# A change to a kernel

A Trainium2 kernel in Tile for eight cores. Each change is traced through the code before it is run; then its result is given, and at the end why.

## The inputs

From the reference program:

~~~python
D_MODEL = 1024
BATCH = 1
SEQ = 512
DEPTH = 1
DEC_BATCH = 1
DEC_SEQ = 512
PAST_LEN = 128
D_RNN = 1280
LRU_BLOCKS = 16
LRU_BW = D_RNN // LRU_BLOCKS
LRU_C = 8.0
LRU_CONV = 4
ATT_GROUPS = ((128, 1), (512, 4), (2048, 16))
N_GROUPS = len(ATT_GROUPS)
HEADS_PER_GROUP = 8
HEAD_DIM = 64
ATT_COLS = N_GROUPS * HEADS_PER_GROUP * HEAD_DIM
ATT_OUT = HEADS_PER_GROUP * HEAD_DIM
ROT_DIM = HEAD_DIM // 4
ROPE_THETA = 500000.0
D_FF = 3 * D_MODEL
FFN_CONV = 3
EPS = 1e-6
NEG = -1e30
IN_COLS = 2 * D_RNN + 3 * ATT_COLS + 2 * D_MODEL
kernel_name = 'hybrid_rglru_dilated_attn_encoder'
_drawn_inputs = setup_float32
def setup_float32(seed: int = 0) -> dict:
    key = jax.random.key(0)
    ks = jax.random.split(key, 24)
    f32 = jnp.float32
    nrm = lambda k, s, sc: jax.random.normal(k, s, f32) * sc
    u = jax.random.uniform(ks[9], (DEPTH, 2, D_RNN), f32, minval=0.9, maxval=0.999)
    a0 = u ** (1.0 / LRU_C)
    lam = jnp.log(a0) - jnp.log1p(-a0)
    return {
        'x_prompt': nrm(ks[0], (BATCH, SEQ, D_MODEL), 1.0),
        'x_sample': nrm(ks[1], (DEC_BATCH, DEC_SEQ, D_MODEL), 1.0),
        'norm1_g': 1.0 + nrm(ks[2], (DEPTH, D_MODEL), 0.02),
        'w_in': nrm(ks[3], (DEPTH, D_MODEL, IN_COLS), D_MODEL ** -0.5),
        'lru_conv_w': nrm(ks[4], (DEPTH, LRU_CONV, D_RNN), LRU_CONV ** -0.5),
        'lru_conv_b': nrm(ks[5], (DEPTH, D_RNN), 0.02),
        'lru_wa': nrm(ks[6], (DEPTH, 2, LRU_BLOCKS, LRU_BW, LRU_BW), LRU_BW ** -0.5),
        'lru_ba': nrm(ks[7], (DEPTH, 2, D_RNN), 0.02),
        'lru_wx': nrm(ks[8], (DEPTH, 2, LRU_BLOCKS, LRU_BW, LRU_BW), LRU_BW ** -0.5),
        'lru_bx': nrm(ks[10], (DEPTH, 2, D_RNN), 0.02),
        'lru_lambda': lam,
        'w_lru_out': nrm(ks[11], (DEPTH, D_RNN, D_MODEL), D_RNN ** -0.5),
        'q_norm_g': 1.0 + nrm(ks[12], (DEPTH, N_GROUPS, HEAD_DIM), 0.02),
        'k_norm_g': 1.0 + nrm(ks[13], (DEPTH, N_GROUPS, HEAD_DIM), 0.02),
        'w_att_out': nrm(ks[14], (DEPTH, ATT_OUT, D_MODEL), ATT_OUT ** -0.5),
        'w_o': nrm(ks[15], (DEPTH, D_MODEL, D_MODEL), D_MODEL ** -0.5),
        'norm2_g': 1.0 + nrm(ks[16], (DEPTH, D_MODEL), 0.02),
        'w_up': nrm(ks[17], (DEPTH, D_MODEL, 2 * D_FF), D_MODEL ** -0.5),
        'ffn_conv_w': nrm(ks[18], (DEPTH, FFN_CONV, D_FF), FFN_CONV ** -0.5),
        'ffn_conv_b': nrm(ks[19], (DEPTH, D_FF), 0.02),
        'w_down': nrm(ks[20], (DEPTH, D_FF, D_MODEL), D_FF ** -0.5),
    }
def setup_float32(seed=0):
    import zlib
    import numpy as np
    out = dict(_drawn_inputs(seed))
    spreads = {}
    factors = {'norm1_g': 5.418,
     'lru_ba': 21.409,
     'lru_bx': 8.0,
     'q_norm_g': 8.0,
     'k_norm_g': 8.0,
     'norm2_g': 14.489,
     'ffn_conv_b': 21.005}
    for name, (base, spread) in spreads.items():
        noise = np.random.default_rng([zlib.crc32(name.encode()), seed]).standard_normal(out[name].shape)
        drawn = base * np.exp(spread * noise) if base else spread * noise
        out[name] = __import__('jax').numpy.asarray(drawn.astype(out[name].dtype))
    for name, factor in factors.items():
        out[name] = (out[name] * factor).astype(out[name].dtype)
    return out
def setup_inputs():
    return {k: jnp.asarray(v).astype(jnp.bfloat16) for k, v in setup_float32(0).items()}
~~~

## The kernel

This version passes the check below.

~~~python
import contextlib
import ml_dtypes
import numpy as np
import concourse.bass as bass
import concourse.tile as tile
from concourse import mybir
from concourse.kernels.custom_comms.operand import DstId, remote_transfer
from concourse.libnrt import PhysicalAddress, logical_to_physical_core_id
from concourse.replica_groups import get_dma_mask_from_physical
BF = mybir.dt.bfloat16
F32 = mybir.dt.float32
I32 = mybir.dt.int32
ACT = mybir.ActivationFunctionType
ALU = mybir.AluOpType
AX = mybir.AxisListType
D = 1024
S = 512
DR = 1280
W = 130
NEG = -1e30
NQ = 4
CQ = 1024 // NQ
EPS = 1e-6
def input_shard_spec():
    return {}
def _consts():
    bf = ml_dtypes.bfloat16
    ident = np.eye(128, dtype=np.float32)
    mask = np.zeros((128, 4, 512), np.float32)
    for t in range(4):
        for m in range(128):
            r, i = divmod(m, 32)
            q = 128 * t + 4 * i + r
            key = 128 * t - 64 + np.arange(256)
            mask[m, t, :256] = np.where((key >= 0) & (key < S) & (np.abs(q - key) <= 64), 0, NEG)
            j = np.arange(128)
            mask[m, t, 256:384] = np.where(np.abs(32 * t + i - j) <= 64, 0, NEG)
            mask[m, t, 384:512] = np.where((32 * t + i - j) % 4 == 0, 0, NEG)
    res = np.zeros((128, W), np.float32)
    res[np.arange(128), np.arange(128) + 1] = 2.0
    edge = np.zeros((128, W), np.float32)
    edge[[0, 2], 0] = 2.0
    edge[[1, 3], W - 1] = 2.0
    pos = np.arange(S, dtype=np.float64)
    inv = 500000.0 ** (-np.arange(0, 16, 2, dtype=np.float64) / 16)
    ang = (pos[:, None] * inv[None, :]).reshape(4, 128, 8).transpose(1, 0, 2)
    cos = np.concatenate([np.cos(ang)] * 2, -1).astype(np.float32)
    sin = np.concatenate([-np.sin(ang), np.sin(ang)], -1).astype(np.float32)
    packed = np.concatenate([ident, res, edge, mask.reshape(128, -1)], 1).astype(bf)
    trig = np.stack([cos, sin], 1).reshape(128, 128).astype(np.float32)
    return packed, trig
def _split_engines(src, dsts):
    free = [get_dma_mask_from_physical(src, d) for d in dsts]
    left, masks = 0xFFFF, [0] * len(dsts)
    per = 16 // len(dsts)
    for i in sorted(range(len(dsts)), key=lambda k: bin(free[k]).count("1")):
        mine = [e for e in range(16) if (free[i] & left) >> e & 1][:per]
        assert len(mine) == per
        masks[i] = sum(1 << e for e in mine)
        left &= ~masks[i]
    return masks
def _place(arm):
    rank = arm.logical % 8
    first = arm.logical - rank
    phys = [logical_to_physical_core_id(first + r, arm.node_id_4, trn_type="TRN2") for r in range(8)]
    return rank, phys
def kernel(tc, ins, outs):
    nc = tc.nc
    es = contextlib.ExitStack()
    with es:
        _body(tc, nc, ins, outs, es)
def _body(tc, nc, ins, outs, es):
    packed_np, trig_np = _consts()
    packed_d = nc.inline_tensor(packed_np, name="k_packed")
    trig_d = nc.inline_tensor(trig_np, name="k_trig")
    def ids(engine):
        p = engine.partition_id()
        return p, p % 4
    sp_pid, sp_j = ids(nc.sync)
    po_pid, po_j = ids(nc.gpsimd)
    ac_pid, ac_j = ids(nc.scalar)
    ve_pid, ve_j = ids(nc.vector)
    batch = {"a": ac_pid // 4, "v": ve_pid // 4, "p": po_pid // 4}
    xp, xs = ins["x_prompt"][0], ins["x_sample"][0]
    w_in = ins["w_in"][0].rearrange("(k p) c -> p k c", p=128)
    w_up = ins["w_up"][0].rearrange("(k p) c -> p k c", p=128)
    w_o = ins["w_o"][0].rearrange("(k p) c -> p k c", p=128)
    w_dn = ins["w_down"][0].rearrange("(f p) c -> p f c", p=128)
    cst = es.enter_context(tc.sbuf_pool(name="cst", bufs=1))
    wpool = es.enter_context(tc.sbuf_pool(name="wpool", bufs=16))
    xch = es.enter_context(tc.sbuf_pool(name="xch", bufs=1))
    ps = es.enter_context(tc.psum_pool(name="ps", bufs=1))
    def bank(tag, bufs, shape, dt=F32):
        return ps.tile(shape, dt, tag=tag, bufs=bufs, name=tag)
    ident_t = cst.tile([128, 128], BF, name="ident_t")
    ident = ident_t[:]
    packed = cst.tile([128, 2 * W + 2048], BF, name="packed")
    resid = packed[:, 0:W]
    edge = packed[:, W : 2 * W]
    masks = packed[:, 2 * W :].rearrange("p (t c) -> p t c", t=4)
    trig = cst.tile([128, 2, 4, 16], F32, name="trig")
    ones = cst.tile([128, 128], BF, name="ones")
    p64 = cst.tile([61, 64], BF, name="p64")
    p128 = cst.tile([104, 128], BF, name="p128")
    p8 = cst.tile([8, 128], BF, name="p8")
    pg = cst.tile([128, 8], F32, name="pg")
    pl = cst.tile([128, 5, 3], F32, name="pl")
    pb = cst.tile([128, 3, 5], F32, name="pb")
    sp = cst.tile([128, 5], F32, name="sp")
    spa = cst.tile([128, 5], F32, name="spa")
    spw = cst.tile([128, 5], F32, name="spw")
    ii = cst.tile([128, 64], BF, name="ii")
    gs = cst.tile([128, 3], F32, name="gs")
    pc = cst.tile([128, 104], F32, name="pc")
    xh4 = cst.tile([4, D], BF, name="xh4")
    epst = cst.tile([128, 1], F32, name="epst")
    xo = cst.tile([128, 8, W], BF, name="xo")
    xown = cst.tile([128, D], BF, name="xown")
    stgL = xch.tile([128, 4, 2, W], BF, name="stgL")
    stgM = xch.tile([64, 4, W], BF, name="stgM")
    stgA = xch.tile([128, 4, W], BF, name="stgA")
    rcvL = xch.tile([128, 4, 2, W], BF, name="rcvL")
    rcvM = xch.tile([128, 2, W], BF, name="rcvM")
    tg = xch.tile([128, 2, 8, W], BF, name="tg")
    rcvA = xch.tile([128, 4, W], BF, name="rcvA")
    yall = nc.dram_tensor("yall", [NQ, 8, 128, D // NQ], BF)
    ny = []
    ccs = contextlib.ExitStack()
    cc = ccs.enter_context(
        tc.collective(replica_groups=[list(range(8))], shared_outs=[rcvL[:], rcvM[:], rcvA[:], yall[:]], sems=2 + NQ)
    )
    p1 = contextlib.ExitStack()
    pa = contextlib.ExitStack()
    pha = pa.enter_context(tc.sbuf_pool(name="pha", bufs=1, side="right"))
    ph1 = p1.enter_context(tc.sbuf_pool(name="ph1", bufs=1))
    tmp = p1.enter_context(tc.sbuf_pool(name="tmp", bufs=2))
    X = ph1.tile([128, 4, 2, D], BF, tag="X", name="X")
    xnT = pha.tile([128, 8, 640], BF, name="xnT")
    def wtile():
        return wpool.tile([128, 3072], BF, tag="w", name="w")
    def ld(dst, src):
        return nc.sync.dma_start(out=dst, in_=src)
    P, V, A, T = nc.gpsimd, nc.vector, nc.scalar, nc.tensor
    wab = ph1.tile([128, 3, 2, 640], BF, tag="wab", name="wab")
    tc.keep_in_program_order(V.memset(epst[:], EPS))
    tc.keep_in_program_order(V.memset(ones[:], 1.0))
    warm = bank("S", 2, [128, 512])
    for _ in range(48):
        T.matmul(warm[:, 0:128], ones[:], ones[:], start=True, stop=True)
    dummy = cst.tile([128, 1], F32, name="dummy")
    A.activation(dummy[:], epst[:], ACT.Sqrt)
    tc.keep_in_program_order(V.memset(wab[:].rearrange("p a b c -> p (a b c)"), 0.0))
    V.memset(xh4[:], 0.0)
    P.dma_start(out=ident, in_=packed_d[:, 0:128])
    P.dma_start(out=p8[:], in_=ins["norm1_g"][0].rearrange("(r c) -> r c", c=128))
    for t in range(4):
        for b, src in ((0, xp), (1, xs)):
            c = (sp_pid < 4) if b == 0 else (ac_pid >= 4)
            (nc.sync, A)[b].dma_start(out=X[:, t, b, :], in_=src[128 * t : 128 * t + 128, :], cond=c)
    o320 = po_j * 320
    P.dma_start(
        out=p64[0:20, :],
        in_=ins["lru_conv_w"][0][:, bass.ds(o320, 320)].rearrange("v (b c) -> v b c", c=64),
    )
    P.dma_start(out=p64[20:25, :], in_=ins["lru_conv_b"][0][bass.ds(o320, 320)].rearrange("(b c) -> b c", c=64))
    for i, nm in enumerate(("lru_ba", "lru_bx", "lru_lambda")):
        P.dma_start(
            out=p64[25 + 10 * i : 35 + 10 * i, :],
            in_=ins[nm][0][:, bass.ds(o320, 320)].rearrange("v (b c) -> v b c", c=64),
        )
    P.dma_start(out=p64[55:58, :], in_=ins["q_norm_g"][0])
    P.dma_start(out=p64[58:61, :], in_=ins["k_norm_g"][0])
    wl = [wtile()[:, 0:2560].rearrange("p (k c) -> p k c", k=4) for _ in range(2)]
    for h in range(2):
        ks = slice(4 * h, 4 * h + 4)
        ld(wl[h][:, :, 0:320], w_in[:, ks, bass.ds(sp_j * 320, 320)])
        ld(wl[h][:, :, 320:384], w_in[:, ks, bass.ds(sp_j * 320 + (DR + 256), 64)])
        ld(wl[h][:, :, 384:640], w_in[:, ks, bass.ds(sp_j * 320 + DR, 256)])
    wab_loads = []
    for wi, nm in enumerate(("lru_wa", "lru_wx")):
        for b in range(4):
            for r0, r1 in ((0, 80), (0, 48), (0, 80), (0, 16))[b : b + 1] + {1: ((48, 80),), 3: ((16, 80),)}.get(b, ()):
                for c0, c1 in (((0, 80),), ((0, 80),), ((0, 80),), ((0, 16), (16, 80)))[b]:
                    g, c = 80 * b + r0, 80 * b + c0
                    if c < 256:
                        dst = wab[:, g // 128, wi, 0:512].rearrange("p (d c) -> p d c", d=2)[:, :, c : c + c1 - c0]
                    else:
                        dst = wab[:, g // 128, wi, 512:640].rearrange("p (d c) -> p d c", d=2)
                    wab_loads.append(
                        (
                            dst[g % 128 : g % 128 + r1 - r0],
                            ins[nm][0][:, bass.ds(sp_j * 4 + b, 1), r0:r1, c0:c1].rearrange("d o r c -> r (d o) c"),
                        )
                    )
    grow = pha.tile([128, 2, 3, 2, 16], F32, name="grow")
    growb = pha.tile([128, 2, 3, 16], BF, name="growb")
    for i, nm in enumerate(("q_norm_g", "k_norm_g")):
        P.dma_start(out=growb[:, i], in_=ins[nm][0][None, :, 0:16].to_broadcast([128, 3, 16]))
    P.dma_start(out=trig[:], in_=trig_d[:, :].rearrange("p (a t c) -> p a t c", a=2, t=4))
    P.dma_start(out=packed[:], in_=packed_d[:, 128:])
    wqk = [wtile()[:].rearrange("p (k c) -> p k c", k=4) for _ in range(2)]
    for h in range(2):
        for i in range(6):
            ld(
                wqk[h][:, :, 128 * i : 128 * i + 128],
                w_in[:, 4 * h : 4 * h + 4, bass.ds(sp_j * 128 + (2 * DR + 512 * i), 128)],
            )
            for _ in range(2):
                if wab_loads:
                    ld(*wab_loads.pop(0))
    wv = wtile()[:].rearrange("p (k c) -> p k c", k=8)
    for i in range(3):
        ld(wv[:, :, 128 * i : 128 * i + 128], w_in[:, :, bass.ds(sp_j * 128 + (2 * DR + 512 * (i + 6)), 128)])
    GB = [(0, 3), (3, 3), (6, 2)]
    wg = []
    for b0, n in GB:
        for ab in range(2):
            t = wtile()[:].rearrange("p (k c) -> p k c", k=8)
            c0 = 7168 + 1024 * ab + 128 * b0
            ld(t[:, :, 0 : 128 * n], w_in[:, :, c0 : c0 + 128 * n])
            wg.append(t)
    for b, src in ((0, xp), (1, xs)):
        for side in range(2):
            off = (po_j * 128 + 511) % 512 if side == 0 else (po_j * 128 + 128) % 512
            lo, hi = (4 * b + 1, 4 * b + 4) if side == 0 else (4 * b, 4 * b + 3)
            cnd = (po_pid + 8 - lo) % 8 < (hi - lo)
            P.dma_start(out=xh4[2 * b + side : 2 * b + side + 1, :], in_=src[bass.ds(off, 1), :], cond=cnd)
    P.dma_start(out=p128[0:8, :], in_=ins["norm2_g"][0].rearrange("(r c) -> r c", c=128))
    P.dma_start(out=p128[8:80, :], in_=ins["ffn_conv_w"][0].rearrange("j (f c) -> j f c", c=128))
    P.dma_start(out=p128[80:104, :], in_=ins["ffn_conv_b"][0].rearrange("(f c) -> f c", c=128))
    lot = [wtile()[:].rearrange("p (b c) -> p b c", b=3) for _ in range(5)]
    def loa(i):
        return lot[i // 3][:, i % 3, :]
    wlr = ins["w_lru_out"][0]
    for i in range(8):
        r = 320 * (i // 2) + 128 * (i % 2)
        ld(loa(i), wlr[r : r + 128, :])
    for i in range(4):
        r = 320 * i + 256
        ld(loa(8 + i // 2)[64 * (i % 2) : 64 * (i % 2) + 64, :], wlr[r : r + 64, :])
    for i in range(4):
        ld(loa(10 + i), ins["w_att_out"][0][128 * i : 128 * i + 128, :])
    wo = []
    for b0, n in GB:
        t = wtile()[:].rearrange("p (k c) -> p k c", k=8)
        ld(t[:, :, 0 : 128 * n], w_o[:, :, 128 * b0 : 128 * (b0 + n)])
        wo.append(t)
    ffn = [[None] * 3 for _ in range(8)]
    ffn_next = iter([(i, q) for i in range(8) for q in range(3)])
    recent = []
    def load_ffn(n, pool, after=None, paced=False):
        for _ in range(n):
            i, q = next(ffn_next)
            t = pool.tile([128, 3072], BF, tag="w", name="w")
            if q < 2:
                v = t[:].rearrange("p (k c) -> p k c", k=8)
                c0 = 3072 * q + 384 * i
                d = ld(v, w_up[:, :, c0 : c0 + 384])
            else:
                v = t[:].rearrange("p (b c) -> p b c", b=3)
                d = ld(v, w_dn[:, 3 * i : 3 * i + 3, :])
            for dep in (after, recent[-2] if len(recent) > 1 and paced else None):
                if dep is not None:
                    tc.add_manual_dep(
                        d.ins,
                        dep.ins.name,
                        mybir.DependencyInfo(mybir.DependencyClass.Sync, mybir.DependencyReason.DATA),
                        reason="keeps the DMA queue short for the exchanges",
                    )
            after = None
            recent.append(d)
            ffn[i][q] = v
    load_ffn(2, wpool)
    V.memset(stgL[:, 0, :, 0:1], 0.0)
    V.memset(stgL[:, 3, :, 129:130], 0.0)
    V.memset(stgM[:, 0, 0:1], 0.0)
    V.memset(stgM[:, 3, 129:130], 0.0)
    V.memset(stgA[:, 0, 0:1], 0.0)
    V.memset(stgA[:, 3, 129:130], 0.0)
    V.memset(xnT[:, :, 0:64], 0.0)
    V.memset(xnT[:, :, 576:640], 0.0)
    pt0 = bank("tp", 1, [128, 8], BF)
    T.transpose(pt0[:], p8[:], ident[0:8, 0:8])
    V.tensor_copy(pg[:], pt0[:])
    V.tensor_tensor(ii[:], ident[:, 0:64], ident[:, 64:128], ALU.add)
    xns, rss = [], []
    xnB = tmp.tile([128, 5, 512], BF, tag="wsq", bufs=1, name="xnB")
    for t in range(4):
        if t < 2:
            xn = tmp.tile([128, D], BF, tag="a", bufs=2, name="xn")[:]
        else:
            xn = xnB[:, 2 * t - 4 : 2 * t - 2, :].rearrange("p a c -> p (a c)")
        ssq = tmp.tile([128, 1], F32, name="ssq")
        rs = tmp.tile([128, 1], F32, name="rs", bufs=4)
        xa = X[:, t, bass.ds(batch["a"], 1), :].rearrange("p o c -> p (o c)")
        tc.keep_in_program_order(A.activation(xn, xa, ACT.Square, accum_out=ssq[:]))
        tc.keep_in_program_order(A.activation(rs[:], ssq[:], ACT.Sqrt, scale=1.0 / D, bias=epst[:]))
        V.reciprocal(rs[:], rs[:])
        xns.append(xn)
        rss.append(rs)
    for t in range(4):
        xn = xns[t]
        xv = X[:, t, bass.ds(batch["v"], 1), :].rearrange("p o c -> p (o c)")
        V.tensor_scalar(xn, xv, rss[t][:], None, ALU.mult)
        tp = bank(("tp", "g2")[t % 2], 1, [128, 8, 128], BF)
        for k in range(8):
            T.transpose(tp[:, k, :], xn[:, 128 * k : 128 * k + 128], ident)
        cols = slice(64 + 128 * t, 192 + 128 * t)
        nv = 8 if t == 0 else 4
        V.tensor_tensor(
            xnT[:, 0:nv, cols], tp[:, 0:nv], pg[:, 0:nv][:, :, None].to_broadcast([128, nv, 128]), ALU.mult
        )
        for k in range(nv, 8):
            A.activation(xnT[:, k, cols], tp[:, k], ACT.Copy, scale=pg[:, k : k + 1])
    xtT = xnT[:, :, 64:576]
    P.tensor_copy(
        xown[:], X[:, bass.ds(po_j, 1), bass.ds(batch["p"], 1), :].rearrange("p a b c -> p (a b c)")
    )
    pt = bank("tp", 1, [128, 64], BF)
    T.transpose(pt[0:64, 0:61], p64[:], ident[0:61, 0:61])
    T.transpose(pt[64:128, 0:61], p64[:], ident[0:61, 0:61])
    V.memset(pl[:], 0.0)
    ptc = pt[:, 0:25].rearrange("p (v b) -> p v b", b=5)
    V.tensor_copy(pl[0:64], ptc[0:64, :, 0:5:2])
    V.tensor_copy(pl[64:128, :, 0:2], ptc[64:128, :, 1:5:2])
    V.tensor_copy(pl[64:128, :, 2:3], ptc[64:128, :, 4:5])
    ptb = pt[:, 25:55].rearrange("p (k d b) -> p k b d", k=3, d=2)
    for h in range(2):
        hp = slice(64 * h, 64 * h + 64)
        V.tensor_copy(pb[hp, :, 0:4].rearrange("p k (t d) -> p k t d", t=2), ptb[hp, :, h : h + 3 : 2, :])
        V.tensor_copy(pb[hp, :, 4], ptb[hp, :, 4, h])
    qkg = cst.tile([128, 6], F32, name="qkg")
    V.tensor_copy(qkg[:], pt[:, 55:61])
    V.scalar_tensor_tensor(gs[:], qkg[:, 0:3], 0.125, qkg[:, 3:6], ALU.mult, ALU.mult)
    V.memset(gs[0:16, :], 0.125)
    V.memset(gs[64:80, :], 0.125)
    dg = pha.tile([128, 4, 3, 128], BF, name="dg")
    for j in range(4):
        for t in range(2):
            V.tensor_scalar(dg[:, j, t, :], ident, pl[:, j, t : t + 1], None, ALU.mult)
        for h in range(2):
            V.tensor_scalar(
                dg[0:64, j, 2, 64 * h : 64 * h + 64], ident[0:64, 0:64], pl[0:64, j, 2:3], None, ALU.mult
            )
    P.tensor_copy(grow[:, :, :, 0, :], growb[:])
    P.tensor_copy(grow[:, :, :, 1, :], growb[:])
    ropec = pha.tile([128, 4, 12, 16], BF, name="ropec")
    ropes = pha.tile([128, 4, 12, 16], BF, name="ropes")
    g12 = grow[:].rearrange("p a g h c -> p (a g h) c")
    for t in range(4):
        P.tensor_tensor(ropec[:, t], trig[:, 0, t][:, None, :].to_broadcast([128, 12, 16]), g12, ALU.mult)
        P.tensor_tensor(
            ropes[:, t, :, 0:8], trig[:, 1, t, 0:8][:, None, :].to_broadcast([128, 12, 8]), g12[:, :, 8:16], ALU.mult
        )
        P.tensor_tensor(
            ropes[:, t, :, 8:16], trig[:, 1, t, 8:16][:, None, :].to_broadcast([128, 12, 8]), g12[:, :, 0:8], ALU.mult
        )
    P.tensor_copy(xo[:], xnT[:, :, bass.ds(po_j * 128 + 63, W)])
    def proj(lhs, n, parts=1):
        m = bank("mm", 2, [128, 512])
        for h in range(parts):
            cs = slice(512 // parts * h, 512 // parts * (h + 1))
            for k in range(8):
                T.matmul(m[0:n, cs], lhs(k), xtT[:, k, cs], start=k == 0, stop=k == 7)
        return m
    xl = [pha.tile([128, 515], BF, name=f"xl{t}") for t in range(3)]
    xc = [pha.tile([128, 512], BF, name=f"xc{t}") for t in range(3)]
    gt = [ph1.tile([128, 512], BF, name=f"gt{t}") for t in range(3)]
    NP = [128, 128, 64]
    graw = tmp.tile([64, 512], BF, bufs=1, name="graw")
    for t in range(3):
        V.memset(xl[t][:, 0:2], 0.0)
        V.memset(xl[t][:, 514:515], 0.0)
    for t in range(3):
        m = proj(lambda k: wl[k // 4][:, k % 4, 128 * t : 128 * t + 128], 128, 2)
        n = NP[t]
        A.copy(xl[t][0:n, 2:514], m[0:n])
        if t == 0:
            A.activation(sp[:], pb[:, 2, :], ACT.Softplus, scale=-1.0)
            V.tensor_scalar(spa[:], sp[:], -8.0, None, ALU.mult)
            V.tensor_scalar(spw[:], sp[:], 4.0, None, ALU.mult)
        if t == 2:
            A.copy(graw[:], m[64:128])
    for t in range(3):
        n = NP[t]
        m = bank("mm", 2, [128, 512])
        for j in range(4):
            T.matmul(m[:], dg[0:n, j, t, :], xl[t][0:n, j : j + 512], start=j == 0, stop=j == 3)
        A.activation(xc[t][:], m[:], ACT.Identity, bias=pl[:, 4, t : t + 1])
    QS = [(0, 0), (0, 1), (1, 0), (1, 1), (2, 0)]
    pairs = {0: (0, 1), 1: (0, 1, 2), 2: (1, 2)}
    wsq = tmp.tile([128, 5, 512], BF, tag="wsq", bufs=1, name="wsq")
    shared = ph1.tile([128, 4096], F32, tag="X", name="shared")
    ra_ = shared[:, 0:2560].rearrange("p (q c) -> p q c", q=5)
    raws = shared[:, 2560:4096].bitcast(BF).rearrange("p (t a c) -> p t a c", t=4, c=64)
    rr, vv = [], []
    for q, (t, d) in enumerate(QS):
        col = 256 * d + 128 * t if t < 2 else 512
        for wi in range(2):
            m = bank("mm", 2, [128, 512])
            src = pairs[t]
            for i, ti in enumerate(src):
                kk = NP[ti]
                T.matmul(
                    m[:], wab[0:kk, ti, wi, col : col + 128], xc[ti][0:kk], start=i == 0, stop=i == len(src) - 1
                )
            z = ra_[:, q] if wi == 0 else tmp.tile([128, 512], BF, tag="v", bufs=5, name="z")[:]
            tc.keep_in_program_order(A.activation(z, m[:], ACT.Sigmoid, bias=pb[:, wi, q : q + 1]))
            (rr, vv)[wi].append(z)
        P.tensor_tensor(vv[q], vv[q], xc[t][:], ALU.mult)
        tc.keep_in_program_order(A.activation(wsq[:, q], rr[q], ACT.Tanh, scale=spw[:, q : q + 1]))
    def send(pieces, sem):
        for arm in tc.SwitchCoreId([mybir.EngineType.Pool], n=256):
            rank, phys = _place(arm)
            j, g4 = rank % 4, rank - rank % 4
            peers = phys[g4 : g4 + 4]
            masks = _split_engines(arm.pa.phys, peers)
            transfers = []
            for d in range(4):
                pa = PhysicalAddress.from_phys(peers[d])
                engines = [e for e in range(16) if masks[d] >> e & 1]
                for src, dst, ne in pieces(j, d):
                    mine, engines = engines[:ne], engines[ne:]
                    transfers.append(
                        remote_transfer(
                            dst_ids=[DstId(rid=pa.rid, pnc=pa.pnc)],
                            dma_engine_mask=sum(1 << e for e in mine),
                            remote_sem=sem.sem,
                            src=src,
                            dst=dst,
                        )
                    )
            cc.remote_dma_fused(transfers)
    qkv = ph1.tile([128, 3840], BF, tag="wab", name="qkv")
    QT = qkv[:, 0:1536].rearrange("p (g c) -> p g c", g=3)
    KT = qkv[:, 1536:2560].rearrange("p (g c) -> p g c", g=2)
    V12 = qkv[:, 2560:3584].rearrange("p (r c) -> p r c", r=4)
    K0 = ph1.tile([128, 640], BF, name="K0")
    V0 = ph1.tile([128, 5, 128], BF, name="V0")
    V.memset(K0[:, 0:64], 0.0)
    V.memset(K0[:, 576:640], 0.0)
    ss = tmp.tile([128, 4, 12], F32, bufs=1, name="ss")
    yq = tmp.tile([128, 4, 12], F32, bufs=1, name="yq")
    def qk_proj(t):
        raw = raws[:, t]
        sqq = pha.tile([128, 12, 64], BF, tag="sqq", bufs=1, name="sqq")
        for qk in range(2):
            m = bank("S", 2, [128, 512])
            for k in range(8):
                T.matmul(
                    m[:, 0:384],
                    xtT[:, k, 128 * t : 128 * t + 128],
                    wqk[k // 4][:, k % 4, 384 * qk : 384 * qk + 384],
                    start=k == 0,
                    stop=k == 7,
                )
            rw = raw[:, 6 * qk : 6 * qk + 6]
            V.tensor_copy(rw, m[:, 0:384].rearrange("p (a c) -> p a c", c=64))
            V.tensor_tensor(sqq[:, 6 * qk : 6 * qk + 6], rw, rw, ALU.mult)
        V.tensor_reduce(ss[:, t], sqq[:], AX.X, ALU.add)
        ra = pha.tile([128, 12, 16], F32, tag="ra", bufs=1, name="ra")
        rb = pha.tile([128, 12, 16], F32, tag="rb", bufs=1, name="rb")
        P.tensor_tensor(ra[:], raw[:, :, 0:16], ropec[:, t], ALU.mult)
        P.tensor_tensor(rb[:, :, 0:8], raw[:, :, 8:16], ropes[:, t, :, 0:8], ALU.mult)
        P.tensor_tensor(rb[:, :, 8:16], raw[:, :, 0:8], ropes[:, t, :, 8:16], ALU.mult)
        P.tensor_tensor(raw[:, :, 0:16], ra[:], rb[:], ALU.add)
    def pin(i):
        return tc.keep_in_program_order(i)
    qns, tps = {}, {}
    def qk_norm(t):
        qn = qns[t] = pha.tile([128, 12, 64], BF, tag="qn", bufs=3, name="qn")
        pin(V.tensor_tensor(qn[:], raws[:, t], yq[:, t][:, :, None].to_broadcast([128, 12, 64]), ALU.mult))
    def qk_turn(t):
        tp = tps[t] = bank(("tp", "g2")[t % 2], 1, [128, 6, 128], BF)
        for i in range(6):
            pin(T.transpose(tp[:, i, :], qns[t][:, 2 * i : 2 * i + 2, :].rearrange("p a c -> p (a c)"), ident))
        A.copy(K0[:, 64 + 128 * t : 192 + 128 * t], tp[:, 3])
        A.copy(KT[:, :, 128 * t : 128 * t + 128], tp[:, 4:6])
    def q_out(t):
        pin(
            V.tensor_tensor(
                QT[:, :, 128 * t : 128 * t + 128].rearrange("p a (r i) -> p a i r", r=4),
                tps[t][:, 0:3].rearrange("p a (i r) -> p a i r", r=4),
                gs[:][:, :, None, None].to_broadcast([128, 3, 32, 4]),
                ALU.mult,
            )
        )
    for t in range(4):
        qk_proj(t)
    def rms(t):
        return pin(A.activation(yq[:, t], ss[:, t], ACT.Sqrt, scale=1.0 / 64, bias=epst[:]))
    def inv(t):
        pin(V.reciprocal(yq[:, t], yq[:, t]))
    def wroot(t):
        qs = slice(2 * t, min(2 * t + 2, 5))
        pin(A.activation(wsq[:, qs], wsq[:, qs], ACT.Sqrt))
    for q in range(5):
        pin(A.activation(rr[q], rr[q], ACT.Exp, scale=spa[:, q : q + 1]))
    rms(0)
    rms(1)
    wroot(0)
    rms(2)
    wroot(1)
    wroot(2)
    last_sqrt = rms(3)
    def v_near(s):
        m = bank(("T", "O")[s % 2], 1, [128, 512])
        for k in range(8):
            pin(
                T.matmul(
                    m[:, 0:128], xnT[:, k, 128 * s : 128 * s + 128], wv[:, k, 0:128], start=k == 0, stop=k == 7
                )
            )
        A.copy(V0[:, s, :], m[:, 0:128])
    def v_far(r):
        m = bank(("g2", "O")[(r + 1) % 2], 1, [128, 512])
        for k in range(8):
            pin(T.matmul(m[:, 0:256], xtT[:, k, r:512:4], wv[:, k, 128:384], start=k == 0, stop=k == 7))
        A.copy(V12[:, r, :], m[:, 0:256])
    order = mybir.DependencyInfo(mybir.DependencyClass.NoSync, mybir.DependencyReason.DATA)
    def gelu(out, src):
        tc.add_manual_dep(
            A.activation(out, src, ACT.Gelu_apprx_tanh).ins, last_sqrt.ins.name, order, reason="table order"
        )
    def lru_gate(t):
        m = bank("mm", 2, [128, 512])
        for k in range(8):
            pin(
                T.matmul(
                    m[:], wl[k // 4][:, k % 4, 384 + 128 * t : 512 + 128 * t], xtT[:, k, :], start=k == 0, stop=k == 7
                )
            )
        gelu(gt[t][:], m[:])
    for t in range(3):
        inv(t)
    qk_norm(0)
    qk_norm(1)
    lru_gate(0)
    v_near(0)
    v_near(1)
    qk_turn(0)
    q_out(0)
    inv(3)
    qk_norm(2)
    gelu(gt[2][0:64], graw[:])
    lru_gate(1)
    qk_turn(1)
    qk_norm(3)
    q_out(1)
    v_near(2)
    qk_turn(2)
    pin(V.tensor_tensor(vv[0], vv[0], wsq[:, 0], ALU.mult))
    q_out(2)
    v_near(3)
    qk_turn(3)
    pin(V.scalar_tensor_tensor(wsq[:, 0], rr[0], 1.0, vv[0], ALU.add, ALU.mult))
    q_out(3)
    v_near(4)
    for q in range(1, 5):
        P.tensor_tensor(vv[q], vv[q], wsq[:, q], ALU.mult)
        av = pha.tile([128, 512], F32, tag="av", bufs=1, name="av")
        P.tensor_tensor(av[:], rr[q], vv[q], ALU.mult)
        P.tensor_tensor(wsq[:, q], av[:], vv[q], ALU.add)
    units = [(t, h) for t in range(4) for h in range(2)]
    ls, Pms, PTs = {}, {}, {}
    def scores(n):
        t, h = units[n]
        hp = slice(64 * h, 64 * h + 64)
        Sb = bank("S", 2, [128, 512])
        pin(
            T.matmul(
                Sb[:, 0:256], QT[hp, 0, 128 * t : 128 * t + 128], K0[hp, 128 * t : 128 * t + 256], start=True, stop=True
            )
        )
        for g in range(2):
            for r in range(4):
                pin(
                    T.matmul(
                        Sb[32 * r : 32 * r + 32, 256 + 128 * g : 384 + 128 * g],
                        QT[hp, 1 + g, 128 * t + 32 * r : 128 * t + 32 * r + 32],
                        KT[hp, g, r:512:4],
                        start=True,
                        stop=True,
                        skip_group_check=True,
                    )
                )
        Sm = tmp.tile([128, 512], F32, tag="a", bufs=2, name="Sm")
        mx = tmp.tile([128, 1], F32, tag="mx", name="mx")
        pin(
            V.tensor_tensor_reduce(
                out=Sm[:],
                in0=Sb[:],
                in1=masks[:, t],
                scale=-1.0,
                scalar=3e38,
                op0=ALU.add,
                op1=ALU.min,
                accum_out=mx[:],
            )
        )
        Pm = Pms[n] = tmp.tile([128, 512], BF, tag="Pm", bufs=3, name="Pm")
        if h == 0:
            ls[t] = tmp.tile([128, 2], F32, tag="l", bufs=3, name="l")
        A.activation(Pm[:], Sm[:], ACT.Exp, bias=mx[:], scale=-1.0, accum_out=ls[t][:, h : h + 1])
    def turn(n):
        Tb = bank(("T", "tp")[n % 2], 1, [128, 512], BF)
        for b in range(4):
            pin(T.transpose(Tb[:, 128 * b : 128 * b + 128], Pms[n][:, 128 * b : 128 * b + 128], ident))
        PT = PTs[n] = tmp.tile([128, 4, 128], BF, tag="PT", bufs=3, name="PT")
        A.copy(PT[:].rearrange("p b c -> p (b c)"), Tb[:])
    def attend(n):
        t, h = units[n]
        hp = slice(64 * h, 64 * h + 64)
        if h == 0:
            Os[t] = bank(("O", "g2")[t % 2], 1, [128, 128])
        O, PT = Os[t], PTs[n]
        for i in range(2):
            pin(T.matmul(O[:, hp], PT[:, i, :], V0[:, t + i, hp], start=i == 0, stop=False, skip_group_check=True))
        for g in range(2):
            for r in range(4):
                pin(
                    T.matmul(
                        O[32 * r : 32 * r + 32, hp],
                        PT[:, 2 + g, 32 * r : 32 * r + 32],
                        V12[:, r, 128 * g + 64 * h : 128 * g + 64 * h + 64],
                        start=False,
                        stop=g == 1,
                        skip_group_check=True,
                    )
                )
    Ons, Os = {}, {}
    def settle(t):
        rl = tmp.tile([128, 2], F32, tag="rl", name="rl")
        pin(V.reciprocal(rl[:], ls[t][:]))
        On = Ons[t] = tmp.tile([128, 2, 64], BF, tag="On", name="On")
        pin(
            V.tensor_tensor(
                On[:],
                Os[t][:].rearrange("p (h c) -> p h c", h=2),
                rl[:][:, :, None].to_broadcast([128, 2, 64]),
                ALU.mult,
            )
        )
    def settle_out(t):
        turned = bank("tp", 1, [128, 128])
        pin(
            T.matmul(
                turned[:],
                Ons[t][:].rearrange("p h c -> p (h c)"),
                ident.rearrange("p (r i) -> p i r", r=4),
                start=True,
                stop=True,
            )
        )
        A.copy(stgA[:, t, 1:129], turned[:])
    def gate_blocks():
        for gi, (b0, n) in enumerate(GB):
            for ab in range(2):
                m = bank("mm", 2, [128, 3, W])
                for b in range(n):
                    for k in range(8):
                        pin(
                            T.matmul(
                                m[:, b, :],
                                wg[2 * gi + ab][:, k, 128 * b : 128 * b + 128],
                                xo[:, k, :],
                                start=k == 0,
                                stop=k == 7,
                            )
                        )
                    if b == n - 1:
                        A.activation(tg[:, ab, b0 : b0 + n, :], m[:, 0:n], ACT.Tanh, scale=0.5)
                    yield
    gates = gate_blocks()
    hs = []
    def scan(q, ways):
        t = QS[q][0]
        a, u = rr[q], wsq[:, q]
        if len(hs) <= q:
            hs.append(tmp.tile([128, 512], BF, tag="h", bufs=3, name=f"h{q}"))
        h = hs[q]
        for d in ways:
            lo, hi = (0, 128) if t < 2 else (64 * d, 64 * d + 64)
            f = slice(None) if d == 0 else slice(None, None, -1)
            pin(V.tensor_tensor_scan(h[lo:hi, f], a[lo:hi, f], u[lo:hi, f], 0.0, ALU.mult, ALU.add))
        if t < 2 and QS[q][1] == 1:
            P.tensor_tensor(hs[q - 1][:], hs[q - 1][:], h[:], ALU.add)
            stage(t, hs[q - 1])
    def stage(t, hsum):
        n = NP[t]
        st = stgL[:, :, t] if t < 2 else stgM[:]
        e = P if t < 2 else V
        i = e.tensor_tensor(
            st[0:n, :, 1:129],
            hsum[0:n].rearrange("p (s c) -> p s c", s=4),
            gt[t][0:n].rearrange("p (s c) -> p s c", s=4),
            ALU.mult,
        )
        if t == 2:
            pin(i)
        e.tensor_copy(st[0:n, 1:4, 0], st[0:n, 0:3, 128])
        e.tensor_copy(st[0:n, 0:3, 129], st[0:n, 1:4, 1])
    scores(0)
    scan(0, (0,))
    scores(1)
    scan(1, (1,))
    v_far(0)
    turn(0)
    v_far(1)
    scores(2)
    scan(2, (0,))
    turn(1)
    v_far(2)
    scores(3)
    v_far(3)
    pa.close()
    w1 = es.enter_context(tc.sbuf_pool(name="w1", bufs=4, reuse_waits="tile", side="right"))
    load_ffn(4, w1, None, True)
    load_ffn(3, wpool, None, True)
    scans = {0: (3, (1,)), 1: (4, (0,)), 2: (4, (1,))}
    for n in range(9):
        if n < 8:
            attend(n)
        if n < 4:
            scores(n + 4)
        if n % 2 == 1:
            settle(n // 2)
        if n in scans:
            scan(*scans[n])
        if n < 6:
            turn(n + 2)
        if n == 5:
            hsum = bank("mm", 2, [128, 512])
            pin(T.matmul(hsum[0:64], ii[:], hs[4][:], start=True, stop=True))
            stage(2, hsum)
        next(gates)
        if n >= 2 and n % 2 == 0:
            settle_out(n // 2 - 1)
    V.tensor_copy(stgA[:, 1:4, 0], stgA[:, 0:3, 128])
    V.tensor_copy(stgA[:, 0:3, 129], stgA[:, 1:4, 1])
    for _ in gates:
        pass
    pt2 = bank("tp", 1, [128, 104], BF)
    T.transpose(pt2[:], p128[:], ident[0:104, 0:104])
    V.tensor_copy(pc[:], pt2[:])
    def pieces_l(j, d):
        return [
            (stgL[:, d].rearrange("p t c -> p (t c)"), rcvL[:, j].rearrange("p t c -> p (t c)"), 3),
            (stgM[:, d], rcvM[64 * (j % 2) : 64 * (j % 2) + 64, j // 2], 1),
        ]
    send(pieces_l, cc.sems[0])
    cc.wait_inc(cc.sems[0], 16, acquire=[rcvL[:], rcvM[:]])
    send(lambda j, d: [(stgA[:, d], rcvA[:, j], 4)], cc.sems[1])
    sent = P.memset(dummy[:], 0.0)
    cc.wait_inc(cc.sems[1], 16, acquire=[rcvA[:]])
    p1.close()
    w2 = es.enter_context(tc.sbuf_pool(name="w2", bufs=4, reuse_waits="tile"))
    p2 = es.enter_context(tc.sbuf_pool(name="ph2", bufs=1, reuse_waits="tile"))
    t2p = es.enter_context(tc.sbuf_pool(name="t2p", bufs=2, reuse_waits="tile"))
    load_ffn(3, wpool, sent)
    load_ffn(4, w2)
    load_ffn(8, wpool)
    mT = p2.tile([128, 8, W], BF, name="mT")
    ma = []
    for gi, (b0, n) in enumerate(GB):
        m = bank("mm", 2, [128, 3, W])
        for b in range(n):
            for i in range(10):
                T.matmul(
                    m[:, b, :],
                    loa(i)[:, 128 * (b0 + b) : 128 * (b0 + b) + 128],
                    rcvL[:, i // 2, i % 2, :] if i < 8 else rcvM[:, i - 8, :],
                    start=i == 0,
                    stop=i == 9,
                )
        x = t2p.tile([128, 3, W], F32, tag="ma", bufs=3, name="ma")
        V.scalar_tensor_tensor(x[:, 0:n], tg[:, 0, b0 : b0 + n, :], 1.0, m[:, 0:n], ALU.add, ALU.mult)
        ma.append(x)
    for gi, (b0, n) in enumerate(GB):
        m = bank("mm", 2, [128, 3, W])
        for b in range(n):
            for d in range(4):
                T.matmul(
                    m[:, b, :],
                    loa(10 + d)[:, 128 * (b0 + b) : 128 * (b0 + b) + 128],
                    rcvA[:, d, :],
                    start=d == 0,
                    stop=d == 3,
                )
        x = t2p.tile([128, 3, W], F32, tag="mb", name="mb")
        V.scalar_tensor_tensor(x[:, 0:n], tg[:, 1, b0 : b0 + n, :], 1.0, m[:, 0:n], ALU.add, ALU.mult)
        V.tensor_tensor(mT[:, b0 : b0 + n, :], ma[gi][:, 0:n], x[:, 0:n], ALU.add)
    x1b = p2.tile([128, 8, W], BF, name="x1b")
    x1g = p2.tile([128, 8, W], BF, name="x1g")
    sq2 = p2.tile([128, 8, W], BF, name="sq2")
    for gi, (b0, n) in enumerate(GB):
        m = bank("S", 2, [128, 3, W])
        for b in range(n):
            c = 128 * (b0 + b)
            wt, wc = wo[gi], 128 * b
            T.matmul(m[:, b, :], xown[:, c : c + 128], resid, start=True, stop=False)
            T.matmul(
                m[:, b, 0 : W : W - 1], xh4[:, c : c + 128], edge[0:4, 0 : W : W - 1], start=False, stop=False
            )
            for k in range(8):
                T.matmul(m[:, b, :], wt[:, k, wc : wc + 128], mT[:, k, :], start=False, stop=k == 7)
        A.activation(x1b[:, b0 : b0 + n, :], m[:, 0:n], ACT.Copy, scale=0.5)
        A.activation(sq2[:, b0 : b0 + n, :], m[:, 0:n], ACT.Square, scale=0.5)
        V.scalar_tensor_tensor(
            x1g[:, b0 : b0 + n, :],
            m[:, 0:n],
            0.5,
            pc[:, b0 : b0 + n][:, :, None].to_broadcast([128, n, W]),
            ALU.mult,
            ALU.mult,
        )
    ms = bank("g2", 1, [128, 512])
    for b in range(8):
        T.matmul(ms[:, 0:W], ones[:], sq2[:, b, :], start=b == 0, stop=b == 7)
    rsb = p2.tile([128, W], F32, name="rsb")
    A.activation(rsb[:], ms[:, 0:W], ACT.Sqrt, scale=1.0 / D, bias=epst[:])
    V.reciprocal(rsb[:], rsb[:])
    mt = bank("O", 1, [128, 1])
    for b in range(8):
        T.matmul(mt[:], sq2[:, b, 1:129], ones[:, 0:1], start=b == 0, stop=b == 7)
    rst = p2.tile([128, 1], F32, name="rst")
    A.activation(rst[:], mt[:], ACT.Sqrt, scale=1.0 / D, bias=epst[:])
    V.reciprocal(rst[:], rst[:])
    x1t = p2.tile([128, D], BF, name="x1t")
    tp = bank("tp", 1, [128, 8, 128], BF)
    for b in range(8):
        T.transpose(tp[:, b, :], x1b[:, b, 1:129], ident)
    V.tensor_copy(x1t[:], tp[:].rearrange("p b c -> p (b c)"))
    act = p2.tile([128, 24, 128], BF, name="act")
    dn = [bank(b, 1, [128, CQ]) for b in ("O", "T", "g2", "tp")]
    def pe(*args, **kw):
        tc.keep_in_program_order(T.matmul(*args, **kw))
    def up(i):
        mg = bank("mm", 2, [128, 3, W])
        mv = bank("S", 2, [128, 3, W])
        for b in range(3):
            for k in range(8):
                pe(mg[:, b, :], ffn[i][0][:, k, 128 * b : 128 * b + 128], x1g[:, k, :], start=k == 0, stop=k == 7)
        for b in range(3):
            for k in range(8):
                pe(
                    mv[:, b, 0:128],
                    ffn[i][1][:, k, 128 * b : 128 * b + 128],
                    x1g[:, k, 1:129],
                    start=k == 0,
                    stop=k == 7,
                )
        gg = t2p.tile([128, 3, W], BF, tag="gg", name="gg")
        V.tensor_tensor(gg[:], mg[:], rsb[:][:, None, :].to_broadcast([128, 3, W]), ALU.mult)
        ge = t2p.tile([128, 3, 128], BF, tag="ge", name="ge")
        for b in range(3):
            f = 3 * i + b
            c1 = t2p.tile([128, 128], F32, tag="c1", bufs=3, name="c1")
            A.activation(c1[:], gg[:, b, 0:128], ACT.Identity, scale=pc[:, 8 + f : 9 + f], bias=pc[:, 80 + f : 81 + f])
            V.scalar_tensor_tensor(c1[:], gg[:, b, 1:129], pc[:, 32 + f : 33 + f], c1[:], ALU.mult, ALU.add)
            V.scalar_tensor_tensor(c1[:], gg[:, b, 2:130], pc[:, 56 + f : 57 + f], c1[:], ALU.mult, ALU.add)
            A.activation(ge[:, b, :], c1[:], ACT.Gelu_apprx_tanh)
        V.tensor_tensor(act[:, 3 * i : 3 * i + 3, :], ge[:], mv[:, :, 0:128], ALU.mult)
    def down(q, lo, hi):
        for f in range(lo, hi):
            pe(
                dn[q][:],
                act[:, f, :],
                ffn[f // 3][2][:, f % 3, CQ * q : CQ * q + CQ],
                start=f == 0,
                stop=f == 23,
            )
    up(0)
    up(1)
    for i in range(2, 8):
        up(i)
        down(0, 3 * i - 6, 3 * i - 3)
    down(0, 18, 21)
    down(1, 0, 21)
    down(2, 0, 6)
    down(0, 21, 24)
    down(1, 21, 24)
    down(2, 6, 24)
    down(3, 0, 24)
    ysb = p2.tile([128, NQ, CQ], BF, name="ysb")
    for q in range(NQ):
        V.scalar_tensor_tensor(ysb[:, q], dn[q][:], rst[:], x1t[:, CQ * q : CQ * q + CQ], ALU.mult, ALU.add)
        for arm in tc.SwitchCoreId([mybir.EngineType.Pool], n=256):
            rank, phys = _place(arm)
            pa = PhysicalAddress.from_phys(phys[0])
            cc.remote_dma_fused(
                [
                    remote_transfer(
                        dst_ids=[DstId(rid=pa.rid, pnc=pa.pnc)],
                        dma_engine_mask=get_dma_mask_from_physical(arm.pa.phys, phys[0]),
                        remote_sem=cc.sems[2 + q].sem,
                        src=ysb[:, q],
                        dst=yall[q, rank],
                    )
                ]
            )
            if rank == 0:
                inc = sum(bin(get_dma_mask_from_physical(p, phys[0])).count("1") for p in phys)
                cc.wait_inc(cc.sems[2 + q], inc, acquire=[yall[q]])
        for b in range(2):
            (nc.sync, nc.scalar)[b].dma_start(
                out=outs[b][0][:, CQ * q : CQ * q + CQ].rearrange("(r p) c -> r p c", p=128),
                in_=yall[q, 4 * b : 4 * b + 4],
                cond=(sp_pid, ac_pid)[b] < 1,
            )
    ccs.close()
~~~

## The check

Each version is built for the chip and then run in the instruction-level simulator with its race detector on. The run must end, and the outputs must be finite and agree with the reference within bounds. A version can fail by a data race, a semaphore race, a deadlock, NaN or inf, wrong values, a read of memory that it has not written, or a refusal by the build. The simulator fills memory that was never written with NaN and refuses most reads of bytes that still belong to an earlier tile. Tile gives a tile its slot at its first write; tiles of one tag take their slots in the order in which the code first writes them, while other ready work may be reordered; a deadlock over slots is found when the kernel is built.

## Change 1, to the kernel above

~~~diff
--- before.py
+++ after.py
@@ -151,12 +151,12 @@
     A.activation(dummy[:], epst[:], ACT.Sqrt)
     tc.keep_in_program_order(V.memset(wab[:].rearrange("p a b c -> p (a b c)"), 0.0))
     V.memset(xh4[:], 0.0)
-    P.dma_start(out=ident, in_=packed_d[:, 0:128])
-    P.dma_start(out=p8[:], in_=ins["norm1_g"][0].rearrange("(r c) -> r c", c=128))
+    A.dma_start(out=ident, in_=packed_d[:, 0:128])
+    A.dma_start(out=p8[:], in_=ins["norm1_g"][0].rearrange("(r c) -> r c", c=128))
     for t in range(4):
         for b, src in ((0, xp), (1, xs)):
-            c = (sp_pid < 4) if b == 0 else (ac_pid >= 4)
-            (nc.sync, A)[b].dma_start(out=X[:, t, b, :], in_=src[128 * t : 128 * t + 128, :], cond=c)
+            c = (sp_pid < 4) if b == 0 else (sp_pid >= 4)
+            nc.sync.dma_start(out=X[:, t, b, :], in_=src[128 * t : 128 * t + 128, :], cond=c)
     o320 = po_j * 320
     P.dma_start(
         out=p64[0:20, :],
@@ -175,7 +175,6 @@
         ks = slice(4 * h, 4 * h + 4)
         ld(wl[h][:, :, 0:320], w_in[:, ks, bass.ds(sp_j * 320, 320)])
         ld(wl[h][:, :, 320:384], w_in[:, ks, bass.ds(sp_j * 320 + (DR + 256), 64)])
-        ld(wl[h][:, :, 384:640], w_in[:, ks, bass.ds(sp_j * 320 + DR, 256)])
     wab_loads = []
     for wi, nm in enumerate(("lru_wa", "lru_wx")):
         for b in range(4):
@@ -208,6 +207,8 @@
             for _ in range(2):
                 if wab_loads:
                     ld(*wab_loads.pop(0))
+    for h in range(2):
+        ld(wl[h][:, :, 384:640], w_in[:, 4 * h : 4 * h + 4, bass.ds(sp_j * 320 + DR, 256)])
     wv = wtile()[:].rearrange("p (k c) -> p k c", k=8)
     for i in range(3):
         ld(wv[:, :, 128 * i : 128 * i + 128], w_in[:, :, bass.ds(sp_j * 128 + (2 * DR + 512 * (i + 6)), 128)])
@@ -246,7 +247,11 @@
         ld(t[:, :, 0 : 128 * n], w_o[:, :, 128 * b0 : 128 * (b0 + n)])
         wo.append(t)
     ffn = [[None] * 3 for _ in range(8)]
-    ffn_next = iter([(i, q) for i in range(8) for q in range(3)])
+    ffn_next = iter(
+        [(i, q) for i in range(5) for q in range(3)]
+        + [(i, q) for i in range(5, 8) for q in range(2)]
+        + [(i, 2) for i in range(5, 8)]
+    )
     recent = []
     def load_ffn(n, pool, after=None, paced=False):
         for _ in range(n):
@@ -279,10 +284,6 @@
     V.memset(stgA[:, 3, 129:130], 0.0)
     V.memset(xnT[:, :, 0:64], 0.0)
     V.memset(xnT[:, :, 576:640], 0.0)
-    pt0 = bank("tp", 1, [128, 8], BF)
-    T.transpose(pt0[:], p8[:], ident[0:8, 0:8])
-    V.tensor_copy(pg[:], pt0[:])
-    V.tensor_tensor(ii[:], ident[:, 0:64], ident[:, 64:128], ALU.add)
     xns, rss = [], []
     xnB = tmp.tile([128, 5, 512], BF, tag="wsq", bufs=1, name="xnB")
     for t in range(4):
@@ -290,28 +291,66 @@
             xn = tmp.tile([128, D], BF, tag="a", bufs=2, name="xn")[:]
         else:
             xn = xnB[:, 2 * t - 4 : 2 * t - 2, :].rearrange("p a c -> p (a c)")
-        ssq = tmp.tile([128, 1], F32, name="ssq")
-        rs = tmp.tile([128, 1], F32, name="rs", bufs=4)
-        xa = X[:, t, bass.ds(batch["a"], 1), :].rearrange("p o c -> p (o c)")
-        tc.keep_in_program_order(A.activation(xn, xa, ACT.Square, accum_out=ssq[:]))
-        tc.keep_in_program_order(A.activation(rs[:], ssq[:], ACT.Sqrt, scale=1.0 / D, bias=epst[:]))
-        V.reciprocal(rs[:], rs[:])
         xns.append(xn)
-        rss.append(rs)
-    for t in range(4):
-        xn = xns[t]
-        xv = X[:, t, bass.ds(batch["v"], 1), :].rearrange("p o c -> p (o c)")
-        V.tensor_scalar(xn, xv, rss[t][:], None, ALU.mult)
+        rss.append(tmp.tile([128, 1], F32, name="rs", bufs=4))
+    def x_of(t, e):
+        return X[:, t, bass.ds(batch[e], 1), :].rearrange("p o c -> p (o c)")
+    def now(i):
+        return tc.keep_in_program_order(i)
+    def x_rms(t):
+        now(A.activation(rss[t][:], rss[t][:], ACT.Sqrt, scale=1.0 / D, bias=epst[:]))
+    def x_sq(t):
+        if t == 1:
+            now(
+                V.tensor_tensor_reduce(
+                    out=xns[t],
+                    in0=x_of(t, "v"),
+                    in1=x_of(t, "v"),
+                    scale=1.0,
+                    scalar=0.0,
+                    op0=ALU.mult,
+                    op1=ALU.add,
+                    accum_out=rss[t][:],
+                )
+            )
+        else:
+            now(A.activation(xns[t], x_of(t, "a"), ACT.Square, accum_out=rss[t][:]))
+    def x_norm(t):
+        now(V.reciprocal(rss[t][:], rss[t][:]))
+        now(V.tensor_scalar(xns[t], x_of(t, "v"), rss[t][:], None, ALU.mult))
+    def x_turn(t):
         tp = bank(("tp", "g2")[t % 2], 1, [128, 8, 128], BF)
         for k in range(8):
-            T.transpose(tp[:, k, :], xn[:, 128 * k : 128 * k + 128], ident)
+            now(T.transpose(tp[:, k, :], xns[t][:, 128 * k : 128 * k + 128], ident))
         cols = slice(64 + 128 * t, 192 + 128 * t)
         nv = 8 if t == 0 else 4
-        V.tensor_tensor(
-            xnT[:, 0:nv, cols], tp[:, 0:nv], pg[:, 0:nv][:, :, None].to_broadcast([128, nv, 128]), ALU.mult
+        now(
+            V.tensor_tensor(
+                xnT[:, 0:nv, cols], tp[:, 0:nv], pg[:, 0:nv][:, :, None].to_broadcast([128, nv, 128]), ALU.mult
+            )
         )
         for k in range(nv, 8):
             A.activation(xnT[:, k, cols], tp[:, k], ACT.Copy, scale=pg[:, k : k + 1])
+    x_sq(0)
+    x_rms(0)
+    x_sq(2)
+    x_sq(1)
+    x_rms(1)
+    x_rms(2)
+    x_sq(3)
+    x_rms(3)
+    x_norm(0)
+    pt0 = bank("S", 2, [128, 8], BF)
+    T.transpose(pt0[:], p8[:], ident[0:8, 0:8])
+    V.tensor_copy(pg[:], pt0[:])
+    x_norm(1)
+    x_turn(0)
+    x_norm(2)
+    x_turn(1)
+    x_norm(3)
+    x_turn(2)
+    x_turn(3)
+    V.tensor_tensor(ii[:], ident[:, 0:64], ident[:, 64:128], ALU.add)
     xtT = xnT[:, :, 64:576]
     P.tensor_copy(
         xown[:], X[:, bass.ds(po_j, 1), bass.ds(batch["p"], 1), :].rearrange("p a b c -> p (a b c)")
@@ -334,13 +373,13 @@
     V.scalar_tensor_tensor(gs[:], qkg[:, 0:3], 0.125, qkg[:, 3:6], ALU.mult, ALU.mult)
     V.memset(gs[0:16, :], 0.125)
     V.memset(gs[64:80, :], 0.125)
-    dg = pha.tile([128, 4, 3, 128], BF, name="dg")
+    dg = pha.tile([128, 4, 2, 128], BF, name="dg")
     for j in range(4):
-        for t in range(2):
-            V.tensor_scalar(dg[:, j, t, :], ident, pl[:, j, t : t + 1], None, ALU.mult)
+        V.tensor_scalar(dg[:, j, 0, :], ident, pl[:, j, 0:1], None, ALU.mult)
+    for j in range(4):
         for h in range(2):
             V.tensor_scalar(
-                dg[0:64, j, 2, 64 * h : 64 * h + 64], ident[0:64, 0:64], pl[0:64, j, 2:3], None, ALU.mult
+                dg[0:64, j, 1, 64 * h : 64 * h + 64], ident[0:64, 0:64], pl[0:64, j, 2:3], None, ALU.mult
             )
     P.tensor_copy(grow[:, :, :, 0, :], growb[:])
     P.tensor_copy(grow[:, :, :, 1, :], growb[:])
@@ -381,12 +420,20 @@
             V.tensor_scalar(spw[:], sp[:], 4.0, None, ALU.mult)
         if t == 2:
             A.copy(graw[:], m[64:128])
-    for t in range(3):
+    for t in (0, 2):
         n = NP[t]
         m = bank("mm", 2, [128, 512])
         for j in range(4):
-            T.matmul(m[:], dg[0:n, j, t, :], xl[t][0:n, j : j + 512], start=j == 0, stop=j == 3)
+            T.matmul(m[:], dg[0:n, j, t // 2, :], xl[t][0:n, j : j + 512], start=j == 0, stop=j == 3)
         A.activation(xc[t][:], m[:], ACT.Identity, bias=pl[:, 4, t : t + 1])
+    acc = pha.tile([128, 512], F32, tag="av", bufs=1, name="acc")
+    now(V.tensor_scalar(acc[:], xl[1][:, 0:512], pl[:, 0, 1:2], pl[:, 4, 1:2], ALU.mult, ALU.add))
+    for j in range(1, 4):
+        now(
+            V.scalar_tensor_tensor(
+                (acc if j < 3 else xc[1])[:], xl[1][:, j : j + 512], pl[:, j, 1:2], acc[:], ALU.mult, ALU.add
+            )
+        )
     QS = [(0, 0), (0, 1), (1, 0), (1, 1), (2, 0)]
     pairs = {0: (0, 1), 1: (0, 1, 2), 2: (1, 2)}
     wsq = tmp.tile([128, 5, 512], BF, tag="wsq", bufs=1, name="wsq")
~~~

### Trace

1. Hunks in order.
   - `ident` and `p8` loads move from the Pool queue to the Activation queue; both `X` loads now issue from SP, with conds `sp_pid < 4` and `sp_pid >= 4`.
   - The `wl[h][:, :, 384:640]` loads move behind the `wqk` and `wab` loads.
   - `ffn_next` gets a new order.
   - `pt0` moves from tag `tp` to tag `S`, and with `ii` later in the code.
   - The first norm is split into `x_sq`, `x_rms`, `x_norm`, `x_turn`, mostly pinned; `ssq` is gone; row block 1 is squared on VectorE.
   - `dg` shrinks to `[128, 4, 2, 128]`; the conv of block 1 moves from TensorE to VectorE, through `acc` in tag `av`.

2. Queues of the loads. Are `ident`, `p8` and `X` still written before use? The same tiles receive the same bytes, and Tile tracks the writers whatever the issuing engine. The Trainium skill's DMA page gives plain copies to SP or ACT, so the queue is legal. For core 5, `sp_pid >= 4` fills `X[:, t, 1]`, and `batch` is 1 on ACT, DVE and Pool, so only the filled half is read. For core 2, half 0 is filled and read. Closed.

3. Moved `wl` load. Who reads columns 384:640? `proj` reads 128t..128t+128 for t=0,1,2, at most column 383. `lru_gate(0)` reads 384:512 and `lru_gate(1)` 512:640, much later in the code. Slots: each `wl` tile already holds its slot from the 0:320 load; `wqk`, `wv` follow in the same first-write order. The 16 slots of tag `w` are filled by 2 `wl`, 2 `wqk`, 1 `wv`, 6 `wg`, 5 `lot`, so nothing on SP before the moved loads waits for a slot. Closed.

4. `ffn_next`. Counts: 5·3 + 3·2 + 3 = 24 entries; calls take 2+4+3+3+4+8 = 24. Each (i, q) appears once.
   - First: entries 0,1 = (0,0),(0,1) go in `wpool`. `w1` takes 2..5, `wpool` 6..8, then 9..11.
   - `w2` takes 12..15, ending on (5,0). The last `wpool` eight are (5,1),(6,0),(6,1),(7,0),(7,1),(5,2),(6,2),(7,2).
   - Could a load wait on a tile that itself needs a later load? The `wpool` tiles after the first 16 number 3 `wo` + 2 + 3 + 3 + 8 = 19. Retired ones available without the FFN: `wl` 2, `wqk` 2, `wv` 1, `wg` 6, `lot` 5, `wo` 3 = 19. The eight last take `lot` and `wo`, both read before `up(0)`. No FFN tile must retire, so the order of the entries closes no cycle.
   - `t` is viewed by `q < 2` or not, as before, so shapes follow `q`.

5. Slots of the norm. Tag `a` has 2: `xns[0]` first written by the Square of `x_sq(0)`, `xns[1]` by the DVE reduce; both fit. `xnB` is first written in `x_sq(2)`, and `x_sq(3)` writes its columns 2:4 of five; disjoint. `rs` has four tiles and `bufs=4`, so first writes in order 0, 2, 1, 3 need no release. `wsq` later takes `xnB`'s only slot; its first write is the Tanh for q=0, after `x_turn(3)` has read it, and no x step reads `wsq`. Closed.

6. Is the new reduce legal and right? `out=xns[1]` bf16 SBUF, both inputs the same bf16 SBUF row block starting at partition 0, `accum_out` fp32 `[128, 1]`. In `scores` the same instruction uses `scale=-1.0, scalar=3e38, op1=ALU.min`, so `scalar` seeds the reduction; the seed 0.0 with add gives the sum of squares over 1024. The accumulator is fp32, so a low-precision refusal has no hold on it; the bf16 `out` is scratch that `x_norm(1)` overwrites. Each `rss[t]` is written by its square, then root in place, then reciprocal in place: one chain of tracked dependencies.

7. Do the pins lock? ACT order: sq0, rms0, sq2, rms1, rms2, sq3, rms3. DVE: reduce1, norm0, norm1, mult0, norm2, mult1, norm3, mult2, mult3. TensorE: turn0, turn1, turn2, turn3.
   - rms1 needs reduce1, which is first on DVE's list after the memsets and reads only `X`.
   - norm2 needs rms2 and not mult1; turn2 needs the `tp` bank, freed by mult0; mult0 needs `pg`, from the unpinned `pt0` transpose.
   - `pt0` has tag `S` with two banks; `warm` holds one and is written only by the warm-up matmuls. So `pt0` waits for none of the turns, and `qk_proj`'s `S` tiles come later.
   - turn3 needs `g2` from turn1, freed by mult1 and four ACT copies that need `pg`, the transposes and mult1.
   Every edge points to an earlier item; there is no cycle.

8. PSUM. The `pt0` transpose writes 8 bf16 columns, unit step and even count, the form in which the PSUM page says each element lands at its own address. `pt` now follows `x_turn(2)` in `tp`; readers are tracked. The move of `pg` raises a question: does anything read it earlier? The first code line reading it is in `x_turn(0)`, after the `tensor_copy`. `ii` is read only at n == 5. Closed.

9. `dg`. Index 0 is written for all 128 partitions and read for t=0; index 1 is written on partitions 0:64, both column halves, and read with n=64 through `t // 2` = 1 for t=2. No read of index 2 remains.

10. Conv of block 1. `acc = xl[1][0:512]·pl[:,0,1] + pl[:,4,1]`; both pointer scalars are fp32, as the VectorE page requires of a pair. Then j=1 and j=2 add `xl[1][j:j+512]·pl[:,j,1]` in place, and j=3 writes `xc[1]`. j=3 reads columns 3:515, inside 515 columns; 0:2 and 514 are zeroed, 2:514 come from the copy. `pl[:, :, 1]` is filled on both partition halves. The sum equals the four diagonal matmuls plus bias, and fp32 products lose nothing.

11. Tag `av`, one slot: `acc` is first written before any `av` and has the same 2048 bytes per partition; its last read writes `xc[1]`, on which the sigmoids depend, before the Pool `av` work for q=1. Pool waits for the release without holding anything the conv needs. `pha` shrinks by 1024 bytes. The pinned conv on DVE waits for an unpinned ACT copy of `proj(1)`, which needs nothing pinned behind it.

12. Weighing: no fault was met. The riskiest new access is the cross-engine handling of `rss[1]`, written by DVE, rooted on ACT, inverted on DVE; it closes with `x_sq(1)` standing before `x_rms(1)` and `x_norm(1)` on one tracked tile. A small doubt remains about a builder rule on the reduce with bf16 `out`. The forecast is a pass.

Verdict before the run: it passes the check (chance of passing: 88 in 100).

### Result

The version passed the check.

## Why change 1 passed

A near version read memory that it had not written, or went out of bounds:

~~~text
concourse.bass_interp.WorkerFailure: Worker process crashed during simulation: 1 (exit code 1), 2 (exit code 1), 3 (exit code 1), 4 (exit code 1), 5 (exit code 1), 6 (exit code 1), 7 (exit code 1), 8 (exit code 1)
Worker 1 raised RuntimeError: Attempt to read data for sbuf tensor xc2_457 (id: 76) accessed memory that's partially uninitialized
(The other workers' errors are in this exception's `raised`, and on stderr.)
~~~

From that version to this one:

~~~diff
--- before.py
+++ after.py
@@ -374,7 +374,12 @@
     V.memset(gs[0:16, :], 0.125)
     V.memset(gs[64:80, :], 0.125)
-    dg = pha.tile([128, 4, 128], BF, name="dg")
+    dg = pha.tile([128, 4, 2, 128], BF, name="dg")
     for j in range(4):
-        V.tensor_scalar(dg[:, j, :], ident, pl[:, j, 0:1], None, ALU.mult)
+        V.tensor_scalar(dg[:, j, 0, :], ident, pl[:, j, 0:1], None, ALU.mult)
+    for j in range(4):
+        for h in range(2):
+            V.tensor_scalar(
+                dg[0:64, j, 1, 64 * h : 64 * h + 64], ident[0:64, 0:64], pl[0:64, j, 2:3], None, ALU.mult
+            )
     P.tensor_copy(grow[:, :, :, 0, :], growb[:])
     P.tensor_copy(grow[:, :, :, 1, :], growb[:])
@@ -416,19 +421,18 @@
         if t == 2:
             A.copy(graw[:], m[64:128])
-    m = bank("mm", 2, [128, 512])
-    for j in range(4):
-        T.matmul(m[:], dg[:, j, :], xl[0][:, j : j + 512], start=j == 0, stop=j == 3)
-    A.activation(xc[0][:], m[:], ACT.Identity, bias=pl[:, 4, 0:1])
-    for t in (1, 2):
+    for t in (0, 2):
         n = NP[t]
-        acc = pha.tile([128, 512], F32, tag="av", bufs=1, name="acc")
-        now(V.tensor_scalar(acc[0:n], xl[t][0:n, 0:512], pl[0:n, 0, t : t + 1], pl[0:n, 4, t : t + 1], ALU.mult, ALU.add))
-        for j in range(1, 4):
-            dst = acc if j < 3 else xc[t]
-            now(
-                V.scalar_tensor_tensor(
-                    dst[0:n], xl[t][0:n, j : j + 512], pl[0:n, j, t : t + 1], acc[0:n], ALU.mult, ALU.add
-                )
-            )
+        m = bank("mm", 2, [128, 512])
+        for j in range(4):
+            T.matmul(m[:], dg[0:n, j, t // 2, :], xl[t][0:n, j : j + 512], start=j == 0, stop=j == 3)
+        A.activation(xc[t][:], m[:], ACT.Identity, bias=pl[:, 4, t : t + 1])
+    acc = pha.tile([128, 512], F32, tag="av", bufs=1, name="acc")
+    now(V.tensor_scalar(acc[:], xl[1][:, 0:512], pl[:, 0, 1:2], pl[:, 4, 1:2], ALU.mult, ALU.add))
+    for j in range(1, 4):
+        now(
+            V.scalar_tensor_tensor(
+                (acc if j < 3 else xc[1])[:], xl[1][:, j : j + 512], pl[:, j, 1:2], acc[:], ALU.mult, ALU.add
+            )
+        )
     QS = [(0, 0), (0, 1), (1, 0), (1, 1), (2, 0)]
     pairs = {0: (0, 1), 1: (0, 1, 2), 2: (1, 2)}
~~~

The easiest place to break is `xc[2]`. Block 2 holds only 64 channels, but `P.tensor_tensor(vv[q], vv[q], xc[t][:], ALU.mult)` at q=4 has t=2 and reads all 128 partitions, because q=4 carries both directions on two halves.

The line that keeps this right is the doubled diagonal: `dg[0:64, j, 1, 64 * h : 64 * h + 64]` is written for h=0 and h=1. Four matmuls over 64 input partitions therefore give 128 output partitions, the channels twice, and `A.activation(xc[t][:], m[:], ACT.Identity, bias=pl[:, 4, t : t + 1])` writes all 128. The bias is there in both halves through `pl[64:128, :, 2:3]`.

The near version computed block 2 on VectorE into `dst[0:n]` with n=64, so partitions 64 to 127 of `xc[2]` had no writer. Its message names `xc2_457` as "partially uninitialized". It does not name the reader, but the code leaves only the Pool multiply, since the only other readers of `xc[2]`, the gate matmuls, take `xc[ti][0:kk]` with kk=64. The rule comes from the check and the message: no read of unwritten memory.

Block 1 can go to VectorE because all its 128 channels are present: `acc[:]` and `xc[1][:]` are full, and the last tap reads columns 3 to 514 of 515.

The trace in hindsight. The forecast was right. No step's finding is false here, but step 10 misstates a rule: the VectorE page asks only that two pointer scalars share a dtype, not that they be fp32. Step 10 decided the moved block: full height, all four taps inside 515 columns. Step 9 came close on block 2: it noted "read with n=64" and that both column halves of `dg` index 1 are written, but did not ask who reads partitions 64 to 127 of `xc[2]`, so the risk shown by the near version was closed only in its writing half. The pass settles the doubt in step 12 about "a builder rule on the reduce with bf16 `out`": the build accepts it. It also bears out the finding of no cycle in steps 4 and 7. A chip run is not run.

To carry over. When a matmul that duplicates a short block across partitions is replaced by an elementwise form, check every later reader of the result for partitions that only the duplication wrote, here `xc[t][:]` at t=2.
